# A change to a kernel

A Trainium2 kernel in raw Bass for eight cores. Each change is traced through the code before it is run; then its result is given, and at the end why.

## The inputs

From the reference program:

~~~python
D_MODEL = 2048
BATCH = 8
SEQ = 2048
DEPTH = 1
HEAD_DIM = 128
N_HEADS_SB = 8
N_HEADS_FOX = 8
D_SB = N_HEADS_SB * HEAD_DIM
D_FOX = N_HEADS_FOX * HEAD_DIM
D_FF = -(-8 * D_MODEL // (3 * 256)) * 256
Q_BLOCK = 128
RMS_EPS = 1e-6
SPLIT_SIZES = (D_SB, D_SB, D_SB, D_FOX, D_FOX, D_FOX, N_HEADS_FOX, D_MODEL, D_MODEL)
SPLIT_POINTS = (D_SB, 2 * D_SB, 3 * D_SB,
                3 * D_SB + D_FOX, 3 * D_SB + 2 * D_FOX, 3 * D_SB + 3 * D_FOX,
                3 * D_SB + 3 * D_FOX + N_HEADS_FOX,
                3 * D_SB + 3 * D_FOX + N_HEADS_FOX + D_MODEL)
D_IN = 3 * D_SB + 3 * D_FOX + N_HEADS_FOX + 2 * D_MODEL
kernel_name = "hybrid_stickbreak_forgetting_gated_block"
def setup_inputs(seed: int = 0) -> dict:
    key = jax.random.key(seed)
    ks = jax.random.split(key, 14)
    f32 = jnp.float32
    def dense(k, fan_in, fan_out):
        return jax.random.normal(k, (DEPTH, fan_in, fan_out), f32) * (fan_in ** -0.5)
    def gain(k):
        return 1.0 + 0.02 * jax.random.normal(k, (DEPTH, D_MODEL), f32)
    return {
        "x": jax.random.normal(ks[0], (BATCH, SEQ, D_MODEL), f32),
        "norm_mix_pre": gain(ks[1]),
        "norm_mix_post": gain(ks[2]),
        "w_in": dense(ks[3], D_MODEL, D_IN),
        "b_forget": 3.0 + 0.1 * jax.random.normal(ks[4], (DEPTH, N_HEADS_FOX), f32),
        "w_branch_sb": dense(ks[5], D_SB, D_MODEL),
        "w_branch_fox": dense(ks[6], D_FOX, D_MODEL),
        "w_out": dense(ks[7], D_MODEL, D_MODEL),
        "norm_ffn_pre": gain(ks[8]),
        "norm_ffn_post": gain(ks[9]),
        "w_ffn_gate": dense(ks[10], D_MODEL, D_FF),
        "w_ffn_up": dense(ks[11], D_MODEL, D_FF),
        "w_ffn_down": dense(ks[12], D_FF, D_MODEL),
    }
~~~

## The kernel

This version passes the check below. Parts that the changes do not touch are left out, as marked.

~~~python
import numpy as np
import ml_dtypes
from contextlib import ExitStack
import concourse.bass as bass
import concourse.mybir as mybir
from concourse.bass_utils import run_bass_kernel_spmd
F32 = mybir.dt.float32
BF16 = mybir.dt.bfloat16
AF = mybir.ActivationFunctionType
ALU = mybir.AluOpType
D = 2048
S = 2048
NH = 8
DH = 128
DFF = 5632
DIN = 10248
KC = D // 128
FC = DFF // 128
NB = S // 128
NCH = S // 512
EPS = 1e-6
SCALE = DH ** -0.5
COL_F = 6144
COL_GSB = 6152
COL_GFX = 8200
EPOCH = 30000
class Res:
    __slots__ = ("name", "w", "rs")
    def __init__(self, name):
        self.name = name
        self.w = None
        self.rs = {}
class DSem:
    __slots__ = ("sem", "count")
    def __init__(self, sem):
        self.sem = sem
        self.count = 0
class Eng:
    def __init__(self, kb, name):
        self.kb = kb
        self.name = name
        self.sem = kb.new_sem("e_" + name)
        self.own_sems = {self.sem}
        self.count = 0
        self.waited = {}
        self.prog = []
    def wait(self, ev):
        sem, val = ev
        if self.waited.get(sem, 0) >= val:
            return
        self.prog.append(("w", sem, val))
        self.waited[sem] = val
    def tick(self):
        if self.count >= EPOCH:
            self.sem = self.kb.new_sem("e_" + self.name)
            self.own_sems.add(self.sem)
            self.count = 0
        self.count += 1
        return (self.sem, self.count)
    def replay(self, eng):
        for it in self.prog:
            if it[0] == "w":
                eng.wait_ge(it[1], it[2])
            else:
                _, calls, sem, inc = it
                ins = None
                for meth, kw in calls:
                    ins = getattr(eng, meth)(**kw)
                    if inc == 16:
                        ins.then_inc(sem, 16)
                if inc == 1:
                    ins.then_inc(sem, 1)
class KB:
    def __init__(self, nc, stack):
# ... lines 75 to 82 left out
    def new_sem(self, name):
        self.nsem += 1
        return self.stack.enter_context(self.nc.semaphore(f"{name}_{self.nsem}"))
    def dsem(self, name):
        return DSem(self.new_sem("d_" + name))
    @staticmethod
    def _deps(reads, writes):
        evs = []
        for r in reads:
            if r.w is not None:
                evs.append(r.w)
        for r in writes:
            if r.w is not None:
                evs.append(r.w)
            for s, v in r.rs.items():
                evs.append((s, v))
        return evs
    @staticmethod
    def _commit(ev, reads, writes):
        s, v = ev
        for r in reads:
            if r.rs.get(s, 0) < v:
                r.rs[s] = v
        for r in writes:
            r.w = ev
            r.rs = {}
    def op(self, E, meth, kw, reads=(), writes=()):
        return self.group(E, [(meth, kw)], reads, writes)
    def group(self, E, calls, reads=(), writes=()):
        for ev in self._deps(reads, writes):
            if E is self.pe and ev[0] in E.own_sems:
                continue
            E.wait(ev)
        ev = E.tick()
        E.prog.append(("o", list(calls), ev[0], 1))
        self._commit(ev, reads, writes)
        return ev
    def dma(self, Q, ds, out, in_, reads=(), writes=()):
        return self.dma_multi(Q, ds, [(out, in_)], reads, writes)
    def dma_multi(self, Q, ds, pairs, reads=(), writes=()):
        for ev in self._deps(reads, writes):
            Q.wait(ev)
        Q.prog.append(("o", [("dma_start", dict(out=o, in_=i)) for o, i in pairs], ds.sem, 16))
        ds.count += 16 * len(pairs)
        ev = (ds.sem, ds.count)
        self._commit(ev, reads, writes)
        return ev
class Alloc:
    BASE = 16512
    LIMIT = 16512 + 212736
    def __init__(self, nc):
# ... lines 134 to 137 left out
        self.dead = []
    def mark(self):
        return self.top
    def release(self, m):
        keep = []
        for it in self.live:
            (self.dead if it[0] >= m else keep).append(it)
        self.live = keep
        self.top = m
    def kill(self, res):
        keep = []
        for it in self.live:
# ... lines 150 to 170 left out
class Filler:
    def __init__(self, items, nticks):
        self.items = list(items)
        self.left = max(1, nticks)
        self.credit = 0.0
    def tick(self):
        if self.items:
            self.credit += len(self.items) / max(1, self.left)
        self.left -= 1
        while self.credit >= 1.0 - 1e-9 and self.items:
            self.items.pop(0)()
            self.credit -= 1.0
    def burst(self, k):
        for _ in range(k):
            if self.items:
                self.items.pop(0)()
    def flush(self):
        while self.items:
            self.items.pop(0)()
class Slot:
    def __init__(self, kb, name, shape, dtype, dma=False):
        self.t = kb.al.alloc(name, shape, dtype)
        self.r = Res(name)
        kb.al.register(kb.al.last_off, kb.al.last_end, self.r)
        self.ds = kb.dsem(name) if dma else None
        self.kb = kb
        self.name = name
        self.off = kb.al.last_off
    def view(self, shape, dtype):
        kb = self.kb
        kb.al.n += 1
        return kb.nc.alloc_sbuf_tensor_at(f"{self.name}_v{kb.al.n}", shape, dtype, offset=self.off)
def build_nc(debug=None, upto=99):
    nc = bass.Bass("TRN2", target_bir_lowering=False)
    G = {}
    G["xT"] = nc.dram_tensor("xT", [D, S], F32, kind="ExternalInput").ap()
    G["wqkv_t"] = nc.dram_tensor("wqkv_t", [48, 128, KC, 128], F32, kind="ExternalInput").ap()
    G["wf_t"] = nc.dram_tensor("wf_t", [128, KC, 8], F32, kind="ExternalInput").ap()
    G["wg_t"] = nc.dram_tensor("wg_t", [32, 128, KC, 128], F32, kind="ExternalInput").ap()
    G["wb_t"] = nc.dram_tensor("wb_t", [KC, 128, 2 * NH, 128], F32, kind="ExternalInput").ap()
    G["wo_t"] = nc.dram_tensor("wo_t", [KC, 128, KC, 128], F32, kind="ExternalInput").ap()
    G["wfg_t"] = nc.dram_tensor("wfg_t", [FC, 128, KC, 128], F32, kind="ExternalInput").ap()
    G["wfu_t"] = nc.dram_tensor("wfu_t", [FC, 128, KC, 128], F32, kind="ExternalInput").ap()
    G["wfd_t"] = nc.dram_tensor("wfd_t", [KC, 128, FC, 128], F32, kind="ExternalInput").ap()
    G["gains_d"] = nc.dram_tensor("gains", [128, 4 * KC], F32, kind="ExternalInput").ap()
    G["bf_d"] = nc.dram_tensor("bfg", [128, 128], F32, kind="ExternalInput").ap()
    G["cbf_d"] = nc.dram_tensor("cbf", [128, 7 * 128], BF16, kind="ExternalInput").ap()
    G["cf_d"] = nc.dram_tensor("cf32", [128, 2 * 128], F32, kind="ExternalInput").ap()
    G["outT"] = nc.dram_tensor("outT", [D, S], F32, kind="ExternalOutput").ap()
    G["OTs"] = nc.dram_tensor("OTs", [2 * NH, DH, S], BF16).ap()
    G["mixs"] = nc.dram_tensor("mixs", [D, S], F32).ap()
    G["hs"] = nc.dram_tensor("hs", [D, S], F32).ap()
    G["ffs"] = nc.dram_tensor("ffs", [D, S], F32).ap()
    G["dbg"] = None
    if debug is not None:
        G["dbg"] = {k: nc.dram_tensor("dbg_" + k, shp, dt, kind="ExternalOutput").ap()
                    for k, (shp, dt) in debug.items()}
    with ExitStack() as top:
        arena = top.enter_context(nc.sbuf_tensor("arena", [128, 212736], mybir.dt.uint8))
        kb = KB(nc, top)
        kb.al = Alloc(nc)
        banks = []
        for i in range(8):
            t = top.enter_context(nc.psum_tensor(f"ps{i}", [128, 512], F32))
            banks.append((t, Res(f"ps{i}")))
        _emit(nc, kb, banks, G, upto)
        with nc.Block() as block:
            @block.sync
            def _(e):
                kb.sp.replay(e)
            @block.tensor
            def _(e):
                kb.pe.replay(e)
            @block.scalar
            def _(e):
                kb.act.replay(e)
            @block.vector
            def _(e):
                kb.dve.replay(e)
            @block.gpsimd
            def _(e):
                kb.pool.replay(e)
    return nc
def _emit(nc, kb, banks, G, upto):
    PE, ACT, DVE, POOL, SP = kb.pe, kb.act, kb.dve, kb.pool, kb.sp
    al = kb.al
    xT = G["xT"]
    wqkv_t, wf_t, wg_t, wb_t, wo_t = G["wqkv_t"], G["wf_t"], G["wg_t"], G["wb_t"], G["wo_t"]
    wfg_t, wfu_t, wfd_t = G["wfg_t"], G["wfu_t"], G["wfd_t"]
    gains_d, bf_d, cbf_d, cf_d, outT = G["gains_d"], G["bf_d"], G["cbf_d"], G["cf_d"], G["outT"]
    OTs, mixs, hs, ffs, dbg = G["OTs"], G["mixs"], G["hs"], G["ffs"], G["dbg"]
    final_events = []
    cbf = Slot(kb, "cbf", [128, 7 * 128], BF16, dma=True)
    cf = Slot(kb, "cf", [128, 2 * 128], F32, dma=True)
    gains = Slot(kb, "gains", [128, 4 * KC], F32, dma=True)
    bfg = Slot(kb, "bfg", [128, 128], F32, dma=True)
    kb.dma(SP, cbf.ds, cbf.t[:, :], cbf_d, writes=[cbf.r])
    kb.dma(SP, cf.ds, cf.t[:, :], cf_d, writes=[cf.r])
    kb.dma(SP, gains.ds, gains.t[:, :], gains_d, writes=[gains.r])
    kb.dma(SP, bfg.ds, bfg.t[:, :], bf_d, writes=[bfg.r])
    ones_bf = cbf.t[:, 0:128]
    negtri_bf = cbf.t[:, 128:256]
    negones_bf = cbf.t[:, 256:384]
    mstrict_bf = cbf.t[:, 384:512]
    mincl_bf = cbf.t[:, 512:640]
    zeros_bf = cbf.t[:, 640:768]
    ident_bf = cbf.t[:, 768:896]
    tri_f = cf.t[:, 0:128]
    ones_f = cf.t[:, 128:256]
    rstd2 = Slot(kb, "rstd2", [128, S], F32)
    rstdm = Slot(kb, "rstdm", [128, S], F32)
    m_u = al.mark()
    biasT = Slot(kb, "biasT", [128, NCH, NH, NB], F32)
    uT = Slot(kb, "uT", [128, KC, S], BF16)
    m_w = al.mark()
    wf32 = Slot(kb, "wf32", [128, KC, 8], F32, dma=True)
    wfb = Slot(kb, "wfb", [128, KC, 8], BF16)
    zf = Slot(kb, "zf", [128, 128], F32)
    tots = Slot(kb, "tots", [128, 128], F32)
    pre = Slot(kb, "pre", [128, 136], F32)
    cumL = Slot(kb, "cumL", [128, 128], F32)
    wst = [Slot(kb, f"wst{i}", [128, KC, 128], F32, dma=True) for i in range(3)]
    wbf = [[Slot(kb, f"wbf{s}_{j}", [128, KC, 128], BF16) for j in range(3)] for s in range(2)]
    def dump(name, src_ap, src_res, dst_ap=None):
        if dbg is None or name not in dbg:
            return
        ds = kb.dsem("dbg" + name)
        ev = kb.dma(SP, ds, dbg[name] if dst_ap is None else dst_ap, src_ap, reads=[src_res])
        final_events.append(ev)
    def finish():
        for ev in final_events:
            SP.wait(ev)
    def rstd_from_banks(bank_ids, dst_t, dst_r, col0, tmp):
        for i, bi in enumerate(bank_ids):
            bt, br = banks[bi]
            sl = slice(col0 + i * 512, col0 + (i + 1) * 512)
            kb.op(DVE, "tensor_scalar", dict(out=tmp.t[:, 0:512], in0=bt[:, :], scalar1=1.0 / D, scalar2=EPS,
                                             op0=ALU.mult, op1=ALU.add), writes=[br, tmp.r])
            kb.op(ACT, "activation", dict(out=tmp.t[:, 0:512], in_=tmp.t[:, 0:512], func=AF.Ln), writes=[tmp.r])
            kb.op(ACT, "activation", dict(out=dst_t[:, sl], in_=tmp.t[:, 0:512], func=AF.Exp, scale=-0.5),
                  reads=[tmp.r], writes=[dst_r])
    m0 = al.mark()
    xs = [Slot(kb, f"xs{i}", [128, S], F32, dma=True) for i in range(2)]
    sq = [Slot(kb, f"sq{i}", [128, S], BF16) for i in range(2)]
    rstd1 = Slot(kb, "rstd1", [128, S], F32)
    tmp = Slot(kb, "tmp1", [128, 512], F32)
    for c in range(KC):
        x = xs[c % 2]
        q = sq[c % 2]
        kb.dma(SP, x.ds, x.t[:, :], xT[c * 128:(c + 1) * 128, :], writes=[x.r])
        kb.op(ACT, "activation", dict(out=q.t[:, :], in_=x.t[:, :], func=AF.Square),
              reads=[x.r], writes=[q.r])
        for tc in range(NCH):
            bt, br = banks[tc]
            kb.op(PE, "matmul", dict(out=bt[:, :], lhsT=ones_bf, rhs=q.t[:, tc * 512:(tc + 1) * 512],
                                     start=(c == 0), stop=(c == KC - 1)),
                  reads=[q.r, cbf.r], writes=[br])
    rstd_from_banks([0, 1, 2, 3], rstd1.t, rstd1.r, 0, tmp)
    for c in range(KC):
        x = xs[c % 2]
        kb.dma(SP, x.ds, x.t[:, :], xT[c * 128:(c + 1) * 128, :], writes=[x.r])
        kb.op(DVE, "scalar_tensor_tensor", dict(out=uT.t[:, c, :], in0=x.t[:, :], scalar=gains.t[:, c:c + 1],
                                                in1=rstd1.t[:, :], op0=ALU.mult, op1=ALU.mult),
              reads=[x.r, gains.r, rstd1.r], writes=[uT.r])
    dump("rstd1", rstd1.t[:, :], rstd1.r)
    if dbg is not None and "uT" in dbg:
        dump("uT", uT.t[:, :, :], uT.r, dbg["uT"].rearrange("(c p) t -> p c t", p=128))
    al.release(m0)
    if upto <= 1:
        return finish()
    def stage2():
        m0 = al.mark()
        tots2, pre2, cumL2 = tots.t, pre.t, cumL.t
        kb.dma(SP, wf32.ds, wf32.t[:, :, :], wf_t, writes=[wf32.r])
        kb.op(DVE, "tensor_copy", dict(out=wfb.t[:, :, :], in_=wf32.t[:, :, :]), reads=[wf32.r], writes=[wfb.r])
        bF, rF = banks[4]
        for blk in range(NB):
            calls = [("matmul", dict(out=bF[:, blk * 8:(blk + 1) * 8], lhsT=uT.t[:, k, blk * 128:(blk + 1) * 128],
                                     rhs=wfb.t[:, k, :], start=(k == 0), stop=(k == KC - 1))) for k in range(KC)]
            kb.group(PE, calls, reads=[uT.r, wfb.r], writes=[rF])
        kb.op(DVE, "tensor_tensor", dict(out=zf.t[:, :], in0=bF[:, 0:128], in1=bfg.t[:, :], op=ALU.add),
              reads=[bfg.r], writes=[rF, zf.r])
        kb.op(ACT, "activation", dict(out=zf.t[:, :], in_=zf.t[:, :], func=AF.Exp, scale=-1.0), writes=[zf.r])
        kb.op(DVE, "tensor_scalar_add", dict(out=zf.t[:, :], in0=zf.t[:, :], scalar1=1.0), writes=[zf.r])
        kb.op(ACT, "activation", dict(out=zf.t[:, :], in_=zf.t[:, :], func=AF.Ln), writes=[zf.r])
        bW, rW = banks[5]
        bT, rT = banks[6]
        kb.op(PE, "matmul", dict(out=bW[:, 0:128], lhsT=tri_f, rhs=zf.t[:, :], start=True, stop=True),
              reads=[zf.r, cf.r], writes=[rW])
        kb.op(PE, "matmul", dict(out=bT[:, 0:128], lhsT=ones_f, rhs=zf.t[:, :], start=True, stop=True),
              reads=[zf.r, cf.r], writes=[rT])
        kb.op(DVE, "tensor_copy", dict(out=tots2[:, :], in_=bT[:, 0:128]), writes=[rT, tots.r])
        kb.op(DVE, "memset", dict(ap=pre2[:, 0:8], constant=0.0), writes=[pre.r])
        for blk in range(1, NB + 1):
            kb.op(DVE, "tensor_tensor", dict(out=pre2[:, blk * 8:(blk + 1) * 8], in0=pre2[:, (blk - 1) * 8:blk * 8],
                                             in1=tots2[:, (blk - 1) * 8:blk * 8], op=ALU.add),
                  reads=[tots.r], writes=[pre.r])
        kb.op(DVE, "tensor_tensor", dict(out=cumL2[:, :], in0=bW[:, 0:128], in1=pre2[:, 0:128], op=ALU.add),
              reads=[pre.r], writes=[rW, cumL.r])
        for c in range(NCH):
            for h in range(NH):
                pc = 4 * (c + 1) * 8 + h
                kb.op(DVE, "tensor_scalar", dict(out=biasT.t[:, c, h, :], in0=cumL.t[:, h:128:8],
                                                 scalar1=pre.t[:, pc:pc + 1], scalar2=None,
                                                 op0=ALU.subtract),
                      reads=[cumL.r, pre.r], writes=[biasT.r])
        dump("cumL", cumL2[:, :], cumL.r)
        if dbg is not None and "biasT" in dbg:
            dump("biasT", biasT.t[:, :, :, :].rearrange("p a b c -> p (a b c)"), biasT.r)
        al.release(m0)
    m0 = al.mark()
    qkv = []
    for par in range(2):
        q_ = Slot(kb, f"qT{par}", [128, S], BF16)
        k_ = Slot(kb, f"kT{par}", [128, S], BF16)
        v_ = Slot(kb, f"V{par}", [128, NB, 128], BF16)
        qkv.append((q_, k_, v_, None))
    VT = Slot(kb, "VT", [128, S], BF16)
    Eb = [Slot(kb, f"E{i}", [128, 512], F32) for i in range(2)]
    SPb = [Slot(kb, f"SP{i}", [128, 512], BF16) for i in range(4)]
    Wb = [Slot(kb, f"W{i}", [128, 512], BF16) for i in range(4)]
    Rb = [[Slot(kb, f"R{p}_{i}", [128, 512], BF16) for i in range(2)] for p in range(2)]
    rec = Slot(kb, "rec", [128, 512], F32)
    ocp = Slot(kb, "ocp", [128, 512], F32)
    Ost = [Slot(kb, f"Ost{i}", [128, 512], BF16, dma=True) for i in range(2)]
    OT_res = [[Res(f"OT{hh}_{c}") for c in range(NCH)] for hh in range(2 * NH)]
    cnt = {"w": 0, "p": 0, "z": 0, "o": 0}
    zb = [banks[2], banks[3], banks[4], banks[5]]
    pb = [banks[0], banks[1]]
    def load_head(hh, ws):
        br, h = divmod(hh, NH)
        casts = []
        for j in range(3):
            ci = br * 24 + j * 8 + h
            sl = wst[cnt["w"] % 3]
            cnt["w"] += 1
            kb.dma(SP, sl.ds, sl.t[:, :, :], wqkv_t[ci], writes=[sl.r])
            dst = wbf[ws][j]
            def cast(sl=sl, dst=dst):
                kb.op(DVE, "tensor_copy", dict(out=dst.t[:, :, :], in_=sl.t[:, :, :]), reads=[sl.r], writes=[dst.r])
            casts.append(cast)
        return casts
    def proj_items(ws, par):
        wq, wk, wv = wbf[ws]
        qT, kT, V, V2 = qkv[par]
        items = []
        def qk_item(wsl, dst, tc, sc):
            st_ = {}
            def f0():
                bt, br_ = pb[cnt["p"] % 2]
                cnt["p"] += 1
                st_["b"] = (bt, br_)
                kb.group(PE, [("matmul", dict(out=bt[:, :], lhsT=wsl.t[:, k, :],
                                              rhs=uT.t[:, k, tc * 512:(tc + 1) * 512],
                                              start=(k == 0), stop=False)) for k in range(KC // 2)],
                         reads=[wsl.r, uT.r], writes=[br_])
            def f1():
                bt, br_ = st_["b"]
                kb.group(PE, [("matmul", dict(out=bt[:, :], lhsT=wsl.t[:, k, :],
                                              rhs=uT.t[:, k, tc * 512:(tc + 1) * 512],
                                              start=False, stop=(k == KC - 1))) for k in range(KC // 2, KC)],
                         reads=[wsl.r, uT.r], writes=[br_])
                kb.op(DVE, "tensor_scalar", dict(out=dst.t[:, tc * 512:(tc + 1) * 512], in0=bt[:, :],
                                                 scalar1=sc, scalar2=None, op0=ALU.mult),
                      writes=[br_, dst.r])
            return [f0, f1]
        def vt_items():
            its = []
            for tc in range(NCH):
                its += qk_item(wv, VT, tc, 1.0)
            def tr(g):
                def f():
                    bt, br_ = pb[cnt["p"] % 2]
                    cnt["p"] += 1
                    btb = bt[:, :].bitcast(BF16)
                    kb.group(PE, [("transpose", dict(out=btb[:, j * 128:(j + 1) * 128],
                                                     in_=VT.t[:, (8 * g + j) * 128:(8 * g + j + 1) * 128],
                                                     identity=ident_bf)) for j in range(8)],
                             reads=[VT.r, cbf.r], writes=[br_])
                    kb.op(DVE, "tensor_copy", dict(out=V.t[:, 8 * g:8 * g + 8, :].rearrange("p a b -> p (a b)"),
                                                   in_=btb[:, 0:1024]), writes=[br_, V.r])
                return f
            its += [tr(0), tr(1)]
            return its
        for tc in range(NCH):
            items += qk_item(wk, kT, tc, 1.0)
        items += vt_items()
        for tc in range(NCH):
            items += qk_item(wq, qT, tc, SCALE)
        return items
    def store_O(hh, c, ost):
        kb.dma(SP, ost.ds, OTs[hh, :, c * 512:(c + 1) * 512], ost.t[:, :], reads=[ost.r],
               writes=[OT_res[hh][c]])
    def attn_sb(hh, par, filler):
        qT, kT, V, V2 = qkv[par]
        seq = []
        for c in range(NCH):
            blocks = list(range(4 * c + 3, -1, -1))
            for j, b in enumerate(blocks):
                seq.append((c, j, b, len(blocks)))
        N = len(seq)
        stt = {}
        ste = {}
        def A_pe(g):
            c, j, b, n = seq[g]
            o = max(0, 128 * (b - 4 * c))
            diag = b >= 4 * c
            zi = cnt["z"]
            cnt["z"] += 1
            bz, rz = zb[zi % 4]
            e, sp = Eb[zi % 2], SPb[zi % 4]
            stt[g] = (o, diag, bz, rz, sp, Wb[zi % 4])
            ste[g] = e
            if j == 0:
                bO, rO = banks[6 + c % 2]
                kb.op(PE, "matmul", dict(out=bO[:, :], lhsT=zeros_bf, rhs=uT.t[:, 0, 0:512], start=True, stop=True),
                      reads=[cbf.r, uT.r], writes=[rO])
                for R_ in Rb[c % 2]:
                    kb.op(POOL, "memset", dict(ap=R_.t[:, :], constant=0.0), writes=[R_.r])
            kb.op(PE, "matmul", dict(out=bz[:, o:512], lhsT=kT.t[:, b * 128:(b + 1) * 128],
                                     rhs=qT.t[:, c * 512 + o:(c + 1) * 512], start=True, stop=True),
                  reads=[kT.r, qT.r], writes=[rz])
# ... lines 493 to 504 left out
        def B1(g):
# ... lines 506 to 508 left out
            R = Rb[c % 2][j % 2]
# ... lines 510 to 553 left out
    def attn_fox(hh, par, filler):
# ... lines 555 to 560 left out
        N = len(seq)
        stt = {}
        zb2 = [banks[2], banks[3]]
        def A_pe(g):
            c, b, n = seq[g]
            o = max(0, 128 * (b - 4 * c))
            zi = cnt["z"]
            cnt["z"] += 1
            bz, rz = zb2[zi % 2]
            stt[g] = (o, bz, rz, Wb[zi % 4])
            if b == 0:
                (bO, rO), (bD, rD) = banks[4 + 2 * (c % 2)], banks[5 + 2 * (c % 2)]
                kb.group(PE, [("matmul", dict(out=bO[:, :], lhsT=zeros_bf, rhs=uT.t[:, 0, 0:512], start=True, stop=True)),
                              ("matmul", dict(out=bD[:, :], lhsT=zeros_bf, rhs=uT.t[:, 0, 0:512], start=True, stop=True))],
                         reads=[cbf.r, uT.r], writes=[rO, rD])
            kb.op(PE, "matmul", dict(out=bz[:, o:512], lhsT=kT.t[:, b * 128:(b + 1) * 128],
                                     rhs=qT.t[:, c * 512 + o:(c + 1) * 512], start=True, stop=True),
                  reads=[kT.r, qT.r], writes=[rz])
        def A_act(g):
            c, b, n = seq[g]
            o, bz, rz, p = stt[g]
            kb.op(ACT, "activation", dict(out=p.t[:, o:512], in_=bz[:, o:512], func=AF.Exp,
                                          bias=biasT.t[:, c, h, b:b + 1]),
                  reads=[biasT.r], writes=[rz, p.r])
            if b >= 4 * c:
                kb.op(POOL, "tensor_tensor", dict(out=p.t[:, o:o + 128], in0=p.t[:, o:o + 128],
                                                  in1=mincl_bf, op=ALU.mult),
                      reads=[cbf.r], writes=[p.r])
        def B(g):
            c, b, n = seq[g]
            o, bz, rz, p = stt.pop(g)
            (bO, rO), (bD, rD) = banks[4 + 2 * (c % 2)], banks[5 + 2 * (c % 2)]
            last = (b == n - 1)
            kb.group(PE, [("matmul", dict(out=bO[:, o:512], lhsT=V.t[:, b, :], rhs=p.t[:, o:512],
                                          start=False, stop=last, skip_group_check=True)),
                          ("matmul", dict(out=bD[:, o:512], lhsT=ones_bf, rhs=p.t[:, o:512],
                                          start=False, stop=last, skip_group_check=True))],
                     reads=[V.r, p.r, cbf.r], writes=[rO, rD])
            if last:
                ost = Ost[cnt["o"] % 2]
                cnt["o"] += 1
                kb.op(ACT, "activation", dict(out=rec.t[:, :], in_=bD[:, :], func=AF.Copy), writes=[rD, rec.r])
                kb.op(DVE, "tensor_copy", dict(out=ocp.t[:, :], in_=bO[:, :]), writes=[rO, ocp.r])
                kb.op(DVE, "reciprocal", dict(out=rec.t[:, :], in_=rec.t[:, :]), writes=[rec.r])
                kb.op(DVE, "tensor_tensor", dict(out=ost.t[:, :], in0=ocp.t[:, :], in1=rec.t[:, :], op=ALU.mult),
                      reads=[rec.r, ocp.r], writes=[ost.r])
                store_O(hh, c, ost)
        for g in range(min(2, N)):
            A_pe(g)
# ... lines 610 to 612 left out
            if g + 1 < N:
                A_act(g + 1)
            B(g)
            if g + 2 < N:
                A_pe(g + 2)
            filler.tick()
    heads = list(range(2 * NH)) if upto >= 4 else G.get("dbg_heads", [0, 8])
    for cst in load_head(heads[0], 0):
        cst()
    if len(heads) > 1:
        for cst in load_head(heads[1], 1):
            cst()
    for it in proj_items(0, 0):
        it()
    stage2()
    for i, hh in enumerate(heads):
        items = proj_items((i + 1) % 2, (i + 1) % 2) if i + 1 < len(heads) else []
        if i + 2 < len(heads):
            casts = load_head(heads[i + 2], i % 2)
            items[8:8] = casts
        filler = Filler(items, 40)
        if hh < NH:
            attn_sb(hh, i % 2, filler)
        else:
            attn_fox(hh, i % 2, filler)
        filler.flush()
    if dbg is not None and "OT" in dbg:
        ds = kb.dsem("dbgOT")
        allr = [OT_res[hh][c] for hh in heads for c in range(NCH)]
        for hh in heads:
            ev = kb.dma(SP, ds, dbg["OT"][hh], OTs[hh], reads=allr)
        final_events.append(ev)
    al.release(m_w)
    if upto <= 3:
        return finish()
    TH = 1024
    NQ = S // 512
    mix_res = [[Res(f"mix{c}_{q}") for q in range(NQ)] for c in range(KC)]
    h_res = [[Res(f"h{c}_{q}") for q in range(NQ)] for c in range(KC)]
    ff_res = [[Res(f"ff{c}_{q}") for q in range(NQ)] for c in range(KC)]
    nofill = Filler([], 1)
    def stat_mm(bi, sq_ap, sq_res, c):
        sb_t, sb_r = banks[bi]
        kb.op(PE, "matmul", dict(out=sb_t[:, :], lhsT=ones_bf, rhs=sq_ap, start=(c == 0), stop=(c == KC - 1)),
              reads=[sq_res, cbf.r], writes=[sb_r])
    def wview(w, c0, kc):
        return w[:, c0:c0 + 128].rearrange("(k p) c -> p k c", p=128)
    def hpass_items(hf, sbank0):
        xh = [Slot(kb, f"xh{i}", [128, 512], F32, dma=True) for i in range(2)]
# ... lines 662 to 665 left out
        items = []
        def mk(c, tc, n):
            def f():
                q = 2 * hf + tc
                tsl = slice(q * 512, (q + 1) * 512)
                xx, mm, hh_, qq = xh[n % 2], mh[n % 2], hst[n % 2], sqh[n % 3]
                kb.dma(SP, xx.ds, xx.t[:, :], xT[c * 128:(c + 1) * 128, tsl], writes=[xx.r])
                kb.dma(SP, mm.ds, mm.t[:, :], mixs[c * 128:(c + 1) * 128, tsl], reads=[mix_res[c][q]], writes=[mm.r])
                kb.op(DVE, "scalar_tensor_tensor", dict(out=hh_.t[:, :], in0=mm.t[:, :], scalar=gains.t[:, KC + c:KC + c + 1],
                                                        in1=rstdm.t[:, tsl], op0=ALU.mult, op1=ALU.mult),
                      reads=[mm.r, gains.r, rstdm.r], writes=[hh_.r])
                kb.op(POOL, "tensor_tensor", dict(out=hh_.t[:, :], in0=hh_.t[:, :], in1=xx.t[:, :], op=ALU.add),
                      reads=[xx.r], writes=[hh_.r])
                kb.dma(POOL, hh_.ds, hs[c * 128:(c + 1) * 128, tsl], hh_.t[:, :], reads=[hh_.r], writes=[h_res[c][q]])
                kb.op(ACT, "activation", dict(out=qq.t[:, :], in_=hh_.t[:, :], func=AF.Square),
                      reads=[hh_.r], writes=[qq.r])
                if pend:
                    stat_mm(*pend.pop(0))
                pend.append((sbank0 + tc, qq.t[:, :], qq.r, c))
# ... lines 685 to 690 left out
        def fin():
            while pend:
                stat_mm(*pend.pop(0))
# ... lines 694 to 696 left out
        items = []
        def mk(c, tc, n):
            def f():
                q = 2 * hf + tc
                tsl = slice(q * 512, (q + 1) * 512)
                x = hl[n % nbuf]
                kb.dma(SP, x.ds, x.t[:, :], hs[c * 128:(c + 1) * 128, tsl], reads=[h_res[c][q]], writes=[x.r])
                kb.op(DVE, "scalar_tensor_tensor", dict(out=u2.t[:, c, tc * 512:(tc + 1) * 512], in0=x.t[:, :],
                                                        scalar=gains.t[:, 2 * KC + c:2 * KC + c + 1],
                                                        in1=rstd2.t[:, tsl], op0=ALU.mult, op1=ALU.mult),
                      reads=[x.r, gains.r, rstd2.r], writes=[u2.r])
# ... lines 708 to 718 left out
        items = []
        def mk(c, tc, n):
            def f():
                q = 2 * hf + tc
                tsl = slice(q * 512, (q + 1) * 512)
                hh_, ff_, oo = hl[n % nbuf], fl[n % nbuf], ot[n % nbuf]
                kb.dma(SP, hh_.ds, hh_.t[:, :], hs[c * 128:(c + 1) * 128, tsl], reads=[h_res[c][q]], writes=[hh_.r])
                kb.dma(SP, ff_.ds, ff_.t[:, :], ffs[c * 128:(c + 1) * 128, tsl], reads=[ff_res[c][q]], writes=[ff_.r])
                kb.op(DVE, "scalar_tensor_tensor", dict(out=oo.t[:, :], in0=ff_.t[:, :],
                                                        scalar=gains.t[:, 3 * KC + c:3 * KC + c + 1],
                                                        in1=rstd3.t[:, tc * 512:(tc + 1) * 512], op0=ALU.mult, op1=ALU.mult),
                      reads=[ff_.r, gains.r, rstd3.r], writes=[oo.r])
                kb.op(POOL, "tensor_tensor", dict(out=oo.t[:, :], in0=oo.t[:, :], in1=hh_.t[:, :], op=ALU.add),
                      reads=[hh_.r], writes=[oo.r])
                ev = kb.dma(POOL, oo.ds, outT[c * 128:(c + 1) * 128, tsl], oo.t[:, :], reads=[oo.r])
                final_events.append(ev)
# ... lines 735 to 760 left out
        def castA(c, j):
            sl = pendA.pop((c, j))
            dst = wg[c % 2][j]
            kb.op(DVE, "tensor_copy", dict(out=dst.t[:, :, :], in_=sl.t[:, :, :]), reads=[sl.r], writes=[dst.r])
# ... lines 765 to 815 left out
        def fillB(c):
            sl = wst[c % 3]
            kb.dma(SP, sl.ds, sl.t[:, :, :], wo_t[c], writes=[sl.r])
        def castB(c):
            sl = wst[c % 3]
            kb.op(DVE, "tensor_copy", dict(out=wo[c % 2].t[:, :, :], in_=sl.t[:, :, :]), reads=[sl.r], writes=[wo[c % 2].r])
# ... lines 822 to 877 left out
    def GATEUP(hf, filler):
# ... lines 879 to 896 left out
        for f in range(FC):
# ... lines 898 to 917 left out
            filler.tick()
    def DOWN(hf, filler, tc_outer=False):
        t0 = hf * TH
        wst = [Slot(kb, f"wstD{i}", [128, KC, 128], F32, dma=True) for i in range(3)]
# ... lines 922 to 941 left out
        def loadD(c):
            fillD(c)
            castD()
# ... lines 945 to 991 left out
    u2i = u2_items(0, u2, nbuf=6)
    for it in u2i:
        it()
    al.release(mB)
    hp_items, hp_fin = hpass_items(1, 6)
    fill = Filler(hp_items, FC)
    GATEUP(0, fill)
    fill.flush()
    hp_fin()
    rstd_from_banks([6, 7], rstd2.t, rstd2.r, TH, tmpD)
    al.release(mB)
    fill = Filler(u2_items(1, u2), KC)
    DOWN(0, fill)
    fill.flush()
    al.release(mB)
    fill = Filler(final_items(0, rstd3[0]), FC)
    GATEUP(1, fill)
    fill.flush()
    al.release(mB)
    mD = al.mark()
    fbufs_dummy = None
    DOWN(1, nofill, tc_outer=True)
    finish()
def _consts():
    j = np.arange(128)[:, None]
    s = np.arange(128)[None, :]
    cb = np.concatenate([
        np.ones((128, 128)),
        -(j >= s).astype(np.float64),
        -np.ones((128, 128)),
        (j < s).astype(np.float64),
        (j <= s).astype(np.float64),
        np.zeros((128, 128)),
        np.eye(128),
    ], axis=1).astype(ml_dtypes.bfloat16)
    cfm = np.concatenate([(j <= s).astype(np.float32), np.ones((128, 128), np.float32)], axis=1)
    return np.ascontiguousarray(cb), np.ascontiguousarray(cfm)
def make_in_maps(inputs, cores):
    cb, cfm = _consts()
    g = np.stack([np.asarray(inputs[k], np.float32)[0] for k in
                  ("norm_mix_pre", "norm_mix_post", "norm_ffn_pre", "norm_ffn_post")])
    gains = np.ascontiguousarray(g.reshape(4, KC, 128).transpose(2, 0, 1).reshape(128, 4 * KC))
    bfg = np.ascontiguousarray(np.broadcast_to(
        np.tile(np.asarray(inputs["b_forget"], np.float32)[0], NB)[None, :], (128, 128)))
    def tiles(w):
        w = np.asarray(w, np.float32)
        K_, N_ = w.shape
        return np.ascontiguousarray(w.reshape(K_ // 128, 128, N_ // 128, 128).transpose(2, 1, 0, 3))
    w_in = np.asarray(inputs["w_in"], np.float32)[0]
    wb = np.concatenate([tiles(np.asarray(inputs["w_branch_sb"], np.float32)[0]),
                         tiles(np.asarray(inputs["w_branch_fox"], np.float32)[0])], axis=2)
    shared = {
        "wqkv_t": tiles(w_in[:, 0:6144]),
        "wf_t": np.ascontiguousarray(w_in[:, COL_F:COL_F + 8].reshape(KC, 128, 8).transpose(1, 0, 2)),
        "wg_t": tiles(w_in[:, COL_GSB:COL_GSB + 4096]),
        "wb_t": np.ascontiguousarray(wb),
        "wo_t": tiles(np.asarray(inputs["w_out"], np.float32)[0]),
        "wfg_t": tiles(np.asarray(inputs["w_ffn_gate"], np.float32)[0]),
        "wfu_t": tiles(np.asarray(inputs["w_ffn_up"], np.float32)[0]),
        "wfd_t": tiles(np.asarray(inputs["w_ffn_down"], np.float32)[0]),
        "gains": gains, "bfg": bfg, "cbf": cb, "cf32": cfm,
    }
    x = np.asarray(inputs["x"], np.float32)
    maps = []
    for b in cores:
        m = dict(shared)
        m["xT"] = np.ascontiguousarray(x[b].T)
        maps.append(m)
    return maps
def kernel(**inputs):
    nc = build_nc()
    in_maps = make_in_maps(inputs, list(range(8)))
    res = run_bass_kernel_spmd(nc, in_maps, core_ids=list(range(8)))
    out = np.stack([np.ascontiguousarray(np.asarray(r["outT"], np.float32).T) for r in res.results])
    return out
~~~

## The check

Each version is built for the chip and then run in the instruction-level simulator with its race detector on. The run must end, and the outputs must be finite and agree with the reference within bounds. A version can fail by a data race, a semaphore race, a deadlock, NaN or inf, wrong values, a read of memory that it has not written, or a refusal by the build. The simulator fills memory that was never written with NaN and refuses most reads of bytes that still belong to an earlier tile.

## Change 1, to the kernel above

~~~diff
--- before.py
+++ after.py
@@ -215,7 +215,9 @@
     G["gains_d"] = nc.dram_tensor("gains", [128, 4 * KC], F32, kind="ExternalInput").ap()
     G["bf_d"] = nc.dram_tensor("bfg", [128, 128], F32, kind="ExternalInput").ap()
     G["cbf_d"] = nc.dram_tensor("cbf", [128, 7 * 128], BF16, kind="ExternalInput").ap()
-    G["cf_d"] = nc.dram_tensor("cf32", [128, 2 * 128], F32, kind="ExternalInput").ap()
+    G["cf_d"] = nc.dram_tensor("cf32", [128, 2 * 128 + 1], F32, kind="ExternalInput").ap()
+    G["x"] = nc.dram_tensor("x", [S, D], F32, kind="ExternalInput").ap()
+    G["grow"] = nc.dram_tensor("grow", [1, 128, D], F32, kind="ExternalInput").ap()
     G["outT"] = nc.dram_tensor("outT", [D, S], F32, kind="ExternalOutput").ap()
     G["OTs"] = nc.dram_tensor("OTs", [2 * NH, DH, S], BF16).ap()
     G["mixs"] = nc.dram_tensor("mixs", [D, S], F32).ap()
@@ -261,7 +263,7 @@
     OTs, mixs, hs, ffs, dbg = G["OTs"], G["mixs"], G["hs"], G["ffs"], G["dbg"]
     final_events = []
     cbf = Slot(kb, "cbf", [128, 7 * 128], BF16, dma=True)
-    cf = Slot(kb, "cf", [128, 2 * 128], F32, dma=True)
+    cf = Slot(kb, "cf", [128, 2 * 128 + 1], F32, dma=True)
     gains = Slot(kb, "gains", [128, 4 * KC], F32, dma=True)
     bfg = Slot(kb, "bfg", [128, 128], F32, dma=True)
     kb.dma(SP, cbf.ds, cbf.t[:, :], cbf_d, writes=[cbf.r])
@@ -277,11 +279,18 @@
     ident_bf = cbf.t[:, 768:896]
     tri_f = cf.t[:, 0:128]
     ones_f = cf.t[:, 128:256]
+    eps_f = cf.t[:, 256:257]
+    xn, grow = G["x"], G["grow"]
     rstd2 = Slot(kb, "rstd2", [128, S], F32)
     rstdm = Slot(kb, "rstdm", [128, S], F32)
     m_u = al.mark()
     biasT = Slot(kb, "biasT", [128, NCH, NH, NB], F32)
     uT = Slot(kb, "uT", [128, KC, S], BF16)
+    uTr = [uT.r] + [Res(f"uT_{i}") for i in range(1, NB)]
+    def uT_out(i):
+        return uT.t[:, :, i * 128:(i + 1) * 128]
+    def uTs(k, a, b):
+        return uT.t[:, k, a:b]
     m_w = al.mark()
     wf32 = Slot(kb, "wf32", [128, KC, 8], F32, dma=True)
     wfb = Slot(kb, "wfb", [128, KC, 8], BF16)
@@ -309,102 +318,99 @@
             kb.op(ACT, "activation", dict(out=tmp.t[:, 0:512], in_=tmp.t[:, 0:512], func=AF.Ln), writes=[tmp.r])
             kb.op(ACT, "activation", dict(out=dst_t[:, sl], in_=tmp.t[:, 0:512], func=AF.Exp, scale=-0.5),
                   reads=[tmp.r], writes=[dst_r])
-    m0 = al.mark()
-    xs = [Slot(kb, f"xs{i}", [128, S], F32, dma=True) for i in range(2)]
-    sq = [Slot(kb, f"sq{i}", [128, S], BF16) for i in range(2)]
-    rstd1 = Slot(kb, "rstd1", [128, S], F32)
-    tmp = Slot(kb, "tmp1", [128, 512], F32)
-    for c in range(KC):
-        x = xs[c % 2]
-        q = sq[c % 2]
-        kb.dma(SP, x.ds, x.t[:, :], xT[c * 128:(c + 1) * 128, :], writes=[x.r])
-        kb.op(ACT, "activation", dict(out=q.t[:, :], in_=x.t[:, :], func=AF.Square),
-              reads=[x.r], writes=[q.r])
-        for tc in range(NCH):
-            bt, br = banks[tc]
-            kb.op(PE, "matmul", dict(out=bt[:, :], lhsT=ones_bf, rhs=q.t[:, tc * 512:(tc + 1) * 512],
-                                     start=(c == 0), stop=(c == KC - 1)),
-                  reads=[q.r, cbf.r], writes=[br])
-    rstd_from_banks([0, 1, 2, 3], rstd1.t, rstd1.r, 0, tmp)
-    for c in range(KC):
-        x = xs[c % 2]
-        kb.dma(SP, x.ds, x.t[:, :], xT[c * 128:(c + 1) * 128, :], writes=[x.r])
-        kb.op(DVE, "scalar_tensor_tensor", dict(out=uT.t[:, c, :], in0=x.t[:, :], scalar=gains.t[:, c:c + 1],
-                                                in1=rstd1.t[:, :], op0=ALU.mult, op1=ALU.mult),
-              reads=[x.r, gains.r, rstd1.r], writes=[uT.r])
-    dump("rstd1", rstd1.t[:, :], rstd1.r)
-    if dbg is not None and "uT" in dbg:
-        dump("uT", uT.t[:, :, :], uT.r, dbg["uT"].rearrange("(c p) t -> p c t", p=128))
-    al.release(m0)
-    if upto <= 1:
-        return finish()
-    def stage2():
-        m0 = al.mark()
-        tots2, pre2, cumL2 = tots.t, pre.t, cumL.t
-        kb.dma(SP, wf32.ds, wf32.t[:, :, :], wf_t, writes=[wf32.r])
-        kb.op(DVE, "tensor_copy", dict(out=wfb.t[:, :, :], in_=wf32.t[:, :, :]), reads=[wf32.r], writes=[wfb.r])
-        bF, rF = banks[4]
-        for blk in range(NB):
-            calls = [("matmul", dict(out=bF[:, blk * 8:(blk + 1) * 8], lhsT=uT.t[:, k, blk * 128:(blk + 1) * 128],
-                                     rhs=wfb.t[:, k, :], start=(k == 0), stop=(k == KC - 1))) for k in range(KC)]
-            kb.group(PE, calls, reads=[uT.r, wfb.r], writes=[rF])
-        kb.op(DVE, "tensor_tensor", dict(out=zf.t[:, :], in0=bF[:, 0:128], in1=bfg.t[:, :], op=ALU.add),
-              reads=[bfg.r], writes=[rF, zf.r])
-        kb.op(ACT, "activation", dict(out=zf.t[:, :], in_=zf.t[:, :], func=AF.Exp, scale=-1.0), writes=[zf.r])
-        kb.op(DVE, "tensor_scalar_add", dict(out=zf.t[:, :], in0=zf.t[:, :], scalar1=1.0), writes=[zf.r])
-        kb.op(ACT, "activation", dict(out=zf.t[:, :], in_=zf.t[:, :], func=AF.Ln), writes=[zf.r])
-        bW, rW = banks[5]
-        bT, rT = banks[6]
-        kb.op(PE, "matmul", dict(out=bW[:, 0:128], lhsT=tri_f, rhs=zf.t[:, :], start=True, stop=True),
-              reads=[zf.r, cf.r], writes=[rW])
-        kb.op(PE, "matmul", dict(out=bT[:, 0:128], lhsT=ones_f, rhs=zf.t[:, :], start=True, stop=True),
-              reads=[zf.r, cf.r], writes=[rT])
-        kb.op(DVE, "tensor_copy", dict(out=tots2[:, :], in_=bT[:, 0:128]), writes=[rT, tots.r])
-        kb.op(DVE, "memset", dict(ap=pre2[:, 0:8], constant=0.0), writes=[pre.r])
-        for blk in range(1, NB + 1):
-            kb.op(DVE, "tensor_tensor", dict(out=pre2[:, blk * 8:(blk + 1) * 8], in0=pre2[:, (blk - 1) * 8:blk * 8],
-                                             in1=tots2[:, (blk - 1) * 8:blk * 8], op=ALU.add),
-                  reads=[tots.r], writes=[pre.r])
-        kb.op(DVE, "tensor_tensor", dict(out=cumL2[:, :], in0=bW[:, 0:128], in1=pre2[:, 0:128], op=ALU.add),
-              reads=[pre.r], writes=[rW, cumL.r])
-        for c in range(NCH):
-            for h in range(NH):
-                pc = 4 * (c + 1) * 8 + h
-                kb.op(DVE, "tensor_scalar", dict(out=biasT.t[:, c, h, :], in0=cumL.t[:, h:128:8],
-                                                 scalar1=pre.t[:, pc:pc + 1], scalar2=None,
-                                                 op0=ALU.subtract),
-                      reads=[cumL.r, pre.r], writes=[biasT.r])
-        dump("cumL", cumL2[:, :], cumL.r)
-        if dbg is not None and "biasT" in dbg:
-            dump("biasT", biasT.t[:, :, :, :].rearrange("p a b c -> p (a b c)"), biasT.r)
-        al.release(m0)
-    m0 = al.mark()
-    qkv = []
-    for par in range(2):
+    def mk_qkv(par):
         q_ = Slot(kb, f"qT{par}", [128, S], BF16)
         k_ = Slot(kb, f"kT{par}", [128, S], BF16)
         v_ = Slot(kb, f"V{par}", [128, NB, 128], BF16)
-        qkv.append((q_, k_, v_, None))
+        return (q_, k_, v_, None)
+    qkv = [mk_qkv(0)]
     VT = Slot(kb, "VT", [128, S], BF16)
-    Eb = [Slot(kb, f"E{i}", [128, 512], F32) for i in range(2)]
-    SPb = [Slot(kb, f"SP{i}", [128, 512], BF16) for i in range(4)]
-    Wb = [Slot(kb, f"W{i}", [128, 512], BF16) for i in range(4)]
-    Rb = [[Slot(kb, f"R{p}_{i}", [128, 512], BF16) for i in range(2)] for p in range(2)]
-    rec = Slot(kb, "rec", [128, 512], F32)
-    ocp = Slot(kb, "ocp", [128, 512], F32)
-    Ost = [Slot(kb, f"Ost{i}", [128, 512], BF16, dma=True) for i in range(2)]
+    m_q = al.mark()
+    xs = [Slot(kb, f"xs{i}", [128, D], F32, dma=True) for i in range(3)]
+    ut = [Slot(kb, f"ut{i}", [128, D], BF16) for i in range(2)]
+    g1 = Slot(kb, "g1", [128, D], F32, dma=True)
+    sqj = Slot(kb, "sqj", [128, D], BF16)
+    rs1 = Slot(kb, "rs1", [128, 64], F32)
     OT_res = [[Res(f"OT{hh}_{c}") for c in range(NCH)] for hh in range(2 * NH)]
     cnt = {"w": 0, "p": 0, "z": 0, "o": 0}
     zb = [banks[2], banks[3], banks[4], banks[5]]
     pb = [banks[0], banks[1]]
-    def load_head(hh, ws):
+    tsem0 = [kb.dsem(f"ta{i}") for i in range(NB)]
+    rs1r = [Res(f"rs1_{i}") for i in range(NB)]
+    def xload(i):
+        kb.dma(SP, xs[i % 3].ds, xs[i % 3].t[:, :], xn[i * 128:(i + 1) * 128, :], writes=[xs[i % 3].r])
+    def front_block(i):
+        x, u = xs[i % 3], ut[i % 2]
+        kb.op(ACT, "activation", dict(out=sqj.t[:, :], in_=x.t[:, :], func=AF.Square, accum_out=rs1.t[:, i:i + 1]),
+              reads=[x.r], writes=[sqj.r, rs1r[i]])
+        kb.op(ACT, "activation", dict(out=rs1.t[:, 16 + i:17 + i], in_=rs1.t[:, i:i + 1], func=AF.Ln, scale=1.0 / D,
+                                      bias=eps_f), reads=[cf.r], writes=[rs1r[i]])
+        kb.op(ACT, "activation", dict(out=rs1.t[:, 32 + i:33 + i], in_=rs1.t[:, 16 + i:17 + i], func=AF.Exp, scale=-0.5),
+              writes=[rs1r[i]])
+        kb.op(DVE, "scalar_tensor_tensor", dict(out=u.t[:, :], in0=x.t[:, :], scalar=rs1.t[:, 32 + i:33 + i],
+                                                in1=g1.t[:, :], op0=ALU.mult, op1=ALU.mult),
+              reads=[x.r, rs1r[i], g1.r], writes=[u.r])
+        if i + 3 < NB:
+            xload(i + 3)
+        for ev in kb._deps([u.r], [uTr[i]]):
+            SP.wait(ev)
+        ds = tsem0[i]
+        SP.prog.append(("o", [("dma_start_transpose", dict(out=uT_out(i), in_=u.t[:, :]))], ds.sem, 16))
+        ds.count += 16
+        kb._commit((ds.sem, ds.count), [u.r], [uTr[i]])
+    bF, rF = banks[4]
+    def f_block(blk):
+        calls = [("matmul", dict(out=bF[:, blk * 8:(blk + 1) * 8], lhsT=uTs(k, blk * 128, (blk + 1) * 128),
+                                 rhs=wfb.t[:, k, :], start=(k == 0), stop=(k == KC - 1))) for k in range(KC)]
+        kb.group(PE, calls, reads=[uTr[blk], wfb.r], writes=[rF])
+    def gate_items():
+        tots2, pre2, cumL2 = tots.t, pre.t, cumL.t
+        def g0():
+            kb.op(DVE, "tensor_tensor", dict(out=zf.t[:, :], in0=bF[:, 0:128], in1=bfg.t[:, :], op=ALU.add),
+                  reads=[bfg.r], writes=[rF, zf.r])
+            kb.op(ACT, "activation", dict(out=zf.t[:, :], in_=zf.t[:, :], func=AF.Exp, scale=-1.0), writes=[zf.r])
+            kb.op(DVE, "tensor_scalar_add", dict(out=zf.t[:, :], in0=zf.t[:, :], scalar1=1.0), writes=[zf.r])
+            kb.op(ACT, "activation", dict(out=zf.t[:, :], in_=zf.t[:, :], func=AF.Ln), writes=[zf.r])
+        def g1_():
+            bt, br_ = pb[cnt["p"] % 2]
+            cnt["p"] += 1
+            kb.op(PE, "matmul", dict(out=bt[:, 0:128], lhsT=tri_f, rhs=zf.t[:, :], start=True, stop=True),
+                  reads=[zf.r, cf.r], writes=[br_])
+            kb.op(PE, "matmul", dict(out=bt[:, 128:256], lhsT=ones_f, rhs=zf.t[:, :], start=True, stop=True),
+                  reads=[zf.r, cf.r], writes=[br_])
+            kb.op(DVE, "tensor_copy", dict(out=tots2[:, :], in_=bt[:, 128:256]), writes=[br_, tots.r])
+            kb.op(DVE, "memset", dict(ap=pre2[:, 0:8], constant=0.0), writes=[pre.r])
+            for blk in range(1, NB + 1):
+                kb.op(DVE, "tensor_tensor", dict(out=pre2[:, blk * 8:(blk + 1) * 8], in0=pre2[:, (blk - 1) * 8:blk * 8],
+                                                 in1=tots2[:, (blk - 1) * 8:blk * 8], op=ALU.add),
+                      reads=[tots.r], writes=[pre.r])
+            kb.op(DVE, "tensor_tensor", dict(out=cumL2[:, :], in0=bt[:, 0:128], in1=pre2[:, 0:128], op=ALU.add),
+                  reads=[pre.r], writes=[br_, cumL.r])
+        def g2_(c):
+            def f():
+                for h in range(NH):
+                    pc = 4 * (c + 1) * 8 + h
+                    kb.op(DVE, "tensor_scalar", dict(out=biasT.t[:, c, h, :], in0=cumL.t[:, h:128:8],
+                                                     scalar1=pre.t[:, pc:pc + 1], scalar2=None,
+                                                     op0=ALU.subtract),
+                          reads=[cumL.r, pre.r], writes=[biasT.r])
+            return f
+        return g0, [g1_] + [g2_(c) for c in range(NCH)]
+    def load_head(hh, ws, early=False):
         br, h = divmod(hh, NH)
         casts = []
         for j in range(3):
             ci = br * 24 + j * 8 + h
             sl = wst[cnt["w"] % 3]
             cnt["w"] += 1
-            kb.dma(SP, sl.ds, sl.t[:, :, :], wqkv_t[ci], writes=[sl.r])
+            if early:
+                if j == 0:
+                    xload(0)
+                    xload(1)
+                    xload(2)
+                    kb.dma(SP, g1.ds, g1.t[:, :], grow[0], writes=[g1.r])
+                    kb.dma(SP, wf32.ds, wf32.t[:, :, :], wf_t, writes=[wf32.r])
+            kb.dma(ACT if early else SP, sl.ds, sl.t[:, :, :], wqkv_t[ci], writes=[sl.r])
             dst = wbf[ws][j]
             def cast(sl=sl, dst=dst):
                 kb.op(DVE, "tensor_copy", dict(out=dst.t[:, :, :], in_=sl.t[:, :, :]), reads=[sl.r], writes=[dst.r])
@@ -423,13 +429,13 @@
                 kb.group(PE, [("matmul", dict(out=bt[:, :], lhsT=wsl.t[:, k, :],
                                               rhs=uT.t[:, k, tc * 512:(tc + 1) * 512],
                                               start=(k == 0), stop=False)) for k in range(KC // 2)],
-                         reads=[wsl.r, uT.r], writes=[br_])
+                         reads=[wsl.r] + uTr[4 * tc:4 * tc + 4], writes=[br_])
             def f1():
                 bt, br_ = st_["b"]
                 kb.group(PE, [("matmul", dict(out=bt[:, :], lhsT=wsl.t[:, k, :],
                                               rhs=uT.t[:, k, tc * 512:(tc + 1) * 512],
                                               start=False, stop=(k == KC - 1))) for k in range(KC // 2, KC)],
-                         reads=[wsl.r, uT.r], writes=[br_])
+                         reads=[wsl.r] + uTr[4 * tc:4 * tc + 4], writes=[br_])
                 kb.op(DVE, "tensor_scalar", dict(out=dst.t[:, tc * 512:(tc + 1) * 512], in0=bt[:, :],
                                                  scalar1=sc, scalar2=None, op0=ALU.mult),
                       writes=[br_, dst.r])
@@ -616,17 +622,44 @@
             if g + 2 < N:
                 A_pe(g + 2)
             filler.tick()
-    heads = list(range(2 * NH)) if upto >= 4 else G.get("dbg_heads", [0, 8])
-    for cst in load_head(heads[0], 0):
+    heads = list(range(2 * NH))
+    c0 = load_head(heads[0], 0, early=True)
+    c1 = None
+    its = proj_items(0, 0)
+    kits, vits, qits = its[0:8], its[8:18], its[18:26]
+    for i in range(NB):
+        front_block(i)
+        if i == 1:
+            kb.op(DVE, "tensor_copy", dict(out=wfb.t[:, :, :], in_=wf32.t[:, :, :]), reads=[wf32.r], writes=[wfb.r])
+        if i == 3:
+            for cst in c0:
+                cst()
+            c1 = load_head(heads[1], 1)
+        if i % 4 == 3:
+            tc = i // 4
+            for b_ in range(4 * tc, 4 * tc + 4):
+                f_block(b_)
+            for it in kits[2 * tc:2 * tc + 2] + vits[2 * tc:2 * tc + 2] + qits[2 * tc:2 * tc + 2]:
+                it()
+    al.release(m_q)
+    qkv.append(mk_qkv(1))
+    Eb = [Slot(kb, f"E{i}", [128, 512], F32) for i in range(2)]
+    SPb = [Slot(kb, f"SP{i}", [128, 512], BF16) for i in range(4)]
+    Wb = [Slot(kb, f"W{i}", [128, 512], BF16) for i in range(4)]
+    Rb = [[Slot(kb, f"R{p}_{i}", [128, 512], BF16) for i in range(2)] for p in range(2)]
+    rec = Slot(kb, "rec", [128, 512], F32)
+    ocp = Slot(kb, "ocp", [128, 512], F32)
+    Ost = [Slot(kb, f"Ost{i}", [128, 512], BF16, dma=True) for i in range(2)]
+    for it in vits[8:10]:
+        it()
+    for cst in c1:
         cst()
-    if len(heads) > 1:
-        for cst in load_head(heads[1], 1):
-            cst()
-    for it in proj_items(0, 0):
-        it()
-    stage2()
+    g0_, gits = gate_items()
+    g0_()
     for i, hh in enumerate(heads):
         items = proj_items((i + 1) % 2, (i + 1) % 2) if i + 1 < len(heads) else []
+        if i == 0:
+            items[4:4] = gits
         if i + 2 < len(heads):
             casts = load_head(heads[i + 2], i % 2)
             items[8:8] = casts
@@ -1024,7 +1057,8 @@
         np.zeros((128, 128)),
         np.eye(128),
     ], axis=1).astype(ml_dtypes.bfloat16)
-    cfm = np.concatenate([(j <= s).astype(np.float32), np.ones((128, 128), np.float32)], axis=1)
+    cfm = np.concatenate([(j <= s).astype(np.float32), np.ones((128, 128), np.float32),
+                          np.full((128, 1), EPS, np.float32)], axis=1)
     return np.ascontiguousarray(cb), np.ascontiguousarray(cfm)
 def make_in_maps(inputs, cores):
     cb, cfm = _consts()
@@ -1049,6 +1083,7 @@
         "wfg_t": tiles(np.asarray(inputs["w_ffn_gate"], np.float32)[0]),
         "wfu_t": tiles(np.asarray(inputs["w_ffn_up"], np.float32)[0]),
         "wfd_t": tiles(np.asarray(inputs["w_ffn_down"], np.float32)[0]),
+        "grow": np.ascontiguousarray(np.broadcast_to(g[0:1, None, :], (1, 128, D))),
         "gains": gains, "bfg": bfg, "cbf": cb, "cf32": cfm,
     }
     x = np.asarray(inputs["x"], np.float32)
@@ -1056,6 +1091,7 @@
     for b in cores:
         m = dict(shared)
         m["xT"] = np.ascontiguousarray(x[b].T)
+        m["x"] = np.ascontiguousarray(x[b])
         maps.append(m)
     return maps
 def kernel(**inputs):
~~~

### Trace

**Step 1. Hunks in order.**
- Dram inputs: `cf32` grows to [128, 257]; new `x` [S, D] and `grow` [1, 128, D].
- `cf` Slot is 257 wide, with `eps_f = cf.t[:, 256:257]`.
- `uTr` is `uT.r` plus 15 new Res, one per 128-token block. `uT_out` and `uTs` are views.
- The old front (banks 0-3, `xs`, `sq`, `rstd1`, `tmp1`) and `stage2` (banks 4, 5, 6) go. `mk_qkv` is split: set 0 and `VT` sit below `m_q`, the rest above it.
- New slots `xs` x3, `ut` x2, `g1`, `sqj`, `rs1`, and 16 semaphores `tsem0`.
- `front_block`, `f_block` (bank 4) and `gate_items` (bank 4, then a `pb` bank).
- `load_head(early=True)` puts its weight loads on ACT.
- `qk_item` reads `uTr[4*tc:4*tc+4]`.
- New driver loop; attention slots are allocated after `al.release(m_q)`; gate items enter head 0's filler.
- Host: `grow`, `x`, and the EPS column.

**Step 2. Host shapes.** `g[0:1, None, :]` is [1,1,2048], broadcast to [1,128,2048]; `grow[0]` is [128,2048], as is `g1`. `cfm` is 128+128+1 = 257 wide, equal to the slot. `xn[i*128:(i+1)*128, :]` is [128,2048] with tokens on partitions. `m["x"]` supplies it.

**Step 3. Space.** From BASE: cbf 1792, cf 1028, gains 256, bfg 512, rstd2 and rstdm 16384, biasT 2048, uT 65536, giving 87556. The six small slots add 2848: 90404. wst 24576 and wbf 24576: 139556. qkv set 0 and VT, 16384: 155940. Front: xs 24576, ut 8192, g1 8192, sqj 4096, rs1 256, giving 201252 of 212736. There are 11 KiB to spare. Attention reaches 155940 + 34816 = 190756. The later stages grow only by cf's 4 bytes plus rounding; their totals are not printed.

**Step 4. Are the statistics ordered on ACT?** Square writes `accum_out=rs1.t[:, i:i+1]` with `writes=[sqj.r, rs1r[i]]`. Ln has `writes=[rs1r[i]]`, so `_deps` returns the Square event. The skip in `group` applies only to `E is self.pe`, so ACT waits on its own semaphore. Exp waits on Ln likewise, and DVE reads `rs1r[i]` before using column 32+i as its scalar. Columns 0-15, 16-31 and 32-47 fit in 64. The value is exp(-0.5 ln(sum/D + eps)), the correct rstd. `eps_f` carries `reads=[cf.r]`. A [128,1] fp32 bias pointer is a form that the Trainium skill's ScalarE page describes, as it does the accumulator output.

**Step 5. Ring of xs and ut.** Block 0 uses xs0 and ut0. After its DVE op, `xload(3)` rewrites xs0 and waits for both readers through `x.r.rs`. Block 2 rewrites ut0: `writes=[u.r]` picks up the transpose's read event, committed by `kb._commit((ds.sem, ds.count), [u.r], [uTr[i]])`, which is `tsem0[0]` at 16. Block 15 uses xs0 and ut1; the last load is `xload(15)` at i = 12. Each `tsem0[i]` receives one transfer, so 16 means that all of it has landed.

**Step 6. Is the transpose legal?** The source is bf16 [128,2048]; the destination is [128,16,128] in SBUF, issued from SP, which is HWDGE. The Trainium skill's DMA page asks for a 2-byte dtype, a partition count that is a multiple of 16, an SBUF destination, 32-byte alignment and no second transposing stream. All 16 transposes are on SP, and no printed line issues one elsewhere. Column offsets i*256 bytes and pitch 4096 are multiples of 32. The base of uT follows the 1028-byte cf, so it depends on the rounding in `alloc`, which is left out. The intended map is out[p,k,t] = u[t, k*128+p], the layout that `uTs(k, ...)` reads. How the builder splits a 3-D destination is not printed.

**Step 7. Readers of uT.** `f_block(blk)` reads `uTr[blk]`. At i = 3 blocks 0-3 are transposed before `kits[0:2]`, which read columns 0-511 under `uTr[0:4]`. At i = 15, tc = 3 reads `uTr[12:16]`. Could the zeroing matmul `rhs=uT.t[:, 0, 0:512]`, with `reads=[cbf.r, uT.r]`, miss blocks 1-3? `uT.r` covers only block 0, but PE already waited on `tsem0[1..3]` in `f_block`, earlier in its own program. Later stages that read under `uT.r` alone have the same cover if they are PE reads, since `f_block` waited for all 16.

**Step 8. Weights.** Early loads put wst0-2 on ACT with no pending use. `c0` is emitted at i = 3, before the projections; `c1 = load_head(heads[1], 1)` follows, and each SP load waits for the cast through `sl.r.rs`. The semaphore goes 16, then 32, and the cast of 16 precedes the second load, so different loads cannot fill one count. `c1` casts come before `load_head(heads[2], 0)`. wf32 is loaded early, cast at i = 1, and used at i = 3.

**Step 9. PSUM.** its = 8 K items, 8+2 V items, 8 Q items, and the slices 0:8, 8:18, 18:26 match. Every f0 is followed by its f1, so the `pb` rotation is never split. Bank 4 takes sixteen complete 8-column groups; a later start clears bits, not data. `g0_` evacuates it before attention uses `zb`.
`items[4:4] = gits` lands after two full pairs. The second matmul of `g1_` clears the bits of its bank while leaving columns 0:128. DVE waits for both through `br_`. Inserting casts at index 8 falls among the `g2_` items, harmlessly. biasT is complete when head 0's filler flushes, and is first read by head 8.

**Step 10. Memory reused after `al.release(m_q)`.** The new slots end 34816 bytes above m_q, so they cover xs, ut and part of g1, whose Res are registered. rs1 lies at 45056 and its real users are `rs1r[i]`, not the registered `rs1.r`. Is that a hole? Attention never reaches it. By the time anything lands there SP has waited, for transpose 15, on the DVE op that last read rs1; other engines come much later behind PE and DVE chains. `register` is left out, but earlier releases rest on it too.
For uT itself, `uTr[1..15]` are unregistered. Attention's zeroing matmuls read `uT.r` after the last projection, and PE events count upward, so waiting on `uT.r` covers the other blocks' PE reads.

**Step 11. Deadlock and names.** Every wait refers to an event emitted earlier, so there is no cycle. `Eb`, `Rb` and `Ost` are assigned before the attention functions are called. `qkv[1]` exists before `proj_items(1, 1)`. Semaphores grow by 18 (16 `tsem0`, one more xs, g1); the total is not printed.

**Step 12. Weighing.** No fault followed from the printed lines. The riskiest new access is the transposing DMA into `uT_out(i)` read by PE; `reads=[uTr[blk], wfb.r]` closes its order. What remains open is the builder's handling of the 3-D destination and the alignment after cf. The forecast is a pass.

Verdict before the run: it passes the check (chance of passing: 84 in 100).

### Result

The version passed the check. It also gave the right result on a Trainium2 chip.

## Why change 1 passed

A near version failed with a data race:

~~~text
RaceCondition: Single-core race (core 0)
WRITE(ut0_31_73) without proper synchronization with prior op WRITE(R0_0_49_91) which is Pool instruction #5, but this WRITE is only synchronized with Pool instructions through #4.
Prior Instruction I-34710 :  PL Memset out=[dt.bfloat16@R0_0_49_91_set:[[512, 128], [1, 512]]] mode=Const constant=0  update:S[e_pool_4]++1
[cut]
~~~

From that version to this one:

~~~diff
--- before.py
+++ after.py
@@ -319,20 +319,17 @@
             kb.op(ACT, "activation", dict(out=dst_t[:, sl], in_=tmp.t[:, 0:512], func=AF.Exp, scale=-0.5),
                   reads=[tmp.r], writes=[dst_r])
-    qkv = []
-    for par in range(2):
+    def mk_qkv(par):
         q_ = Slot(kb, f"qT{par}", [128, S], BF16)
         k_ = Slot(kb, f"kT{par}", [128, S], BF16)
         v_ = Slot(kb, f"V{par}", [128, NB, 128], BF16)
-        qkv.append((q_, k_, v_, None))
-        if par == 0:
-            VT = Slot(kb, "VT", [128, S], BF16)
-            m_q = al.mark()
-            xs = [Slot(kb, f"xs{i}", [128, D], F32, dma=True) for i in range(3)]
-            ut = [Slot(kb, f"ut{i}", [128, D], BF16) for i in range(2)]
-            g1 = Slot(kb, "g1", [128, D], F32, dma=True)
-            sqj = Slot(kb, "sqj", [128, D], BF16)
-            rs1 = Slot(kb, "rs1", [128, 64], F32)
-            al.release(m_q)
-    m_qend = al.mark()
+        return (q_, k_, v_, None)
+    qkv = [mk_qkv(0)]
+    VT = Slot(kb, "VT", [128, S], BF16)
+    m_q = al.mark()
+    xs = [Slot(kb, f"xs{i}", [128, D], F32, dma=True) for i in range(3)]
+    ut = [Slot(kb, f"ut{i}", [128, D], BF16) for i in range(2)]
+    g1 = Slot(kb, "g1", [128, D], F32, dma=True)
+    sqj = Slot(kb, "sqj", [128, D], BF16)
+    rs1 = Slot(kb, "rs1", [128, 64], F32)
     OT_res = [[Res(f"OT{hh}_{c}") for c in range(NCH)] for hh in range(2 * NH)]
     cnt = {"w": 0, "p": 0, "z": 0, "o": 0}
@@ -400,11 +397,4 @@
             return f
         return g0, [g1_] + [g2_(c) for c in range(NCH)]
-    Eb = [Slot(kb, f"E{i}", [128, 512], F32) for i in range(2)]
-    SPb = [Slot(kb, f"SP{i}", [128, 512], BF16) for i in range(4)]
-    Wb = [Slot(kb, f"W{i}", [128, 512], BF16) for i in range(4)]
-    Rb = [[Slot(kb, f"R{p}_{i}", [128, 512], BF16) for i in range(2)] for p in range(2)]
-    rec = Slot(kb, "rec", [128, 512], F32)
-    ocp = Slot(kb, "ocp", [128, 512], F32)
-    Ost = [Slot(kb, f"Ost{i}", [128, 512], BF16, dma=True) for i in range(2)]
     def load_head(hh, ws, early=False):
         br, h = divmod(hh, NH)
@@ -652,4 +642,13 @@
             for it in kits[2 * tc:2 * tc + 2] + vits[2 * tc:2 * tc + 2] + qits[2 * tc:2 * tc + 2]:
                 it()
+    al.release(m_q)
+    qkv.append(mk_qkv(1))
+    Eb = [Slot(kb, f"E{i}", [128, 512], F32) for i in range(2)]
+    SPb = [Slot(kb, f"SP{i}", [128, 512], BF16) for i in range(4)]
+    Wb = [Slot(kb, f"W{i}", [128, 512], BF16) for i in range(4)]
+    Rb = [[Slot(kb, f"R{p}_{i}", [128, 512], BF16) for i in range(2)] for p in range(2)]
+    rec = Slot(kb, "rec", [128, 512], F32)
+    ocp = Slot(kb, "ocp", [128, 512], F32)
+    Ost = [Slot(kb, f"Ost{i}", [128, 512], BF16, dma=True) for i in range(2)]
     for it in vits[8:10]:
         it()
~~~

The easiest place to break is the memory above `m_q`, used first by the front (`xs`, `ut`, `g1`) and then by attention. From `m_q`, `ut0` starts at byte 24576. After `mk_qkv(1)` (12288 bytes), `Eb`, `SPb` and `Wb` (4096 each), `R0_0` also starts at 24576, so the two share bytes.

What keeps it right is that `al.release(m_q)` and the attention `Slot` calls now stand after the `front_block` loop. The front's `Res` objects then already hold their events when `R0_0` is allocated. Passing them on is likely the work of `alloc` and `register`, which are left out.

The near version called `al.release(m_q)` straight after allocating the front, and made `Rb` before any front operation was emitted. No event existed to inherit, and `_deps` sees only each `Res`. The `memset` of `R_.t` on POOL therefore had no wait on the front. The message names this pair: `WRITE(ut0_31_73)` against the Pool Memset on `R0_0_49_91`, synchronized only through Pool #4 where #5 was needed. The memset comes later in emission yet ran first. The rule of two accesses with no ordering wait comes from the message and from `_deps`. The chip's engines are independent too, so the overwrite could harm `R` or `ut` there (not run).

The trace in hindsight. The forecast was right. Step 10 decided it: it saw that attention's 34816 bytes cover `xs`, `ut` and part of `g1`, "whose Res are registered". It did not say that this helps only because attention's `Slot` calls follow the front's operations, and step 12 ranked the transpose as the riskiest access instead. The byte sums recount: 201252 for the front, 190756 for attention, `rs1` at 45056. Step 10 rested on the left-out `register` and `alloc`, step 6 on the left-out rounding in `alloc` and on the builder's handling of a 3-D destination, and step 11 on an unprinted semaphore total. The result settles these for this version: the transpose built and gave right values, on the chip as well, and the semaphores sufficed.

To carry over. Where dependencies are inherited at allocation time, check that each release and the allocation over it come after the code that emits the old buffers' operations, not merely after their allocation.
